# Gated mLSTM and HGRN token mixing with context and output projection

A Trainium2 kernel in Tile, and a series of changes to it. Each change is traced through the code, then its result is given.

The kernel normalises 256 context rows and 1024 token rows, projects them by `w_in`, runs four mLSTM heads and then eight HGRN heads, and projects the result by `w_out` with a gated residual and a layer norm. `weights` loads a block by DMA, copies it to `hi` on the scalar engine and subtracts on the vector engine to get `lo`; `mm3` then makes three matmuls per 128-row slice of the block into a PSUM bank. Generators registered by `side` advance at most one step per `tick` between groups of matmuls; `finish` drains one, and `chain` holds one back until others have left the list. PSUM has five `pj` banks, two `mx` banks and one `mx3` bank, and `prelude` leaves six context products in the five `pj` tiles and the `mx3` tile. Tile's dependency tracking and its slot releases order the engines.

## The inputs

The reference program's inputs, by name, type and shape:

~~~text
x: float32 [1, 1024, 2048]
c: float32 [1, 2048]
ctx: float32 [1, 256, 2048]
c_ctx: float32 [2048]
w_mod: float32 [1, 2048, 6144]
b_mod: float32 [1, 6144]
w_in: float32 [1, 2048, 10256]
conv_w: float32 [1, 3, 3, 2048]
conv_b: float32 [1, 2048]
hg_lb: float32 [2, 2, 1024]
ml_gate_b: float32 [1, 4, 4]
hg_norm_w: float32 [1, 1024]
ml_norm_w: float32 [1, 1024]
w_out: float32 [1, 2048, 2048]
ln_g: float32 [1, 2048]
ln_b: float32 [1, 2048]
~~~

## The kernel

This version passes the check below. Parts that the changes do not touch are left out, as marked.

~~~python
from contextlib import nullcontext
import numpy as np
import concourse.bacc as bacc
import concourse.bass as bass
import concourse.tile as tile
from concourse import mybir
from concourse.bass_utils import run_bass_kernel_spmd
F32 = mybir.dt.float32
F32R = mybir.dt.float32r
U8 = mybir.dt.uint8
AF = mybir.ActivationFunctionType
ALU = mybir.AluOpType
PSUM = bass.MemoryType.PSUM
DRAM = bass.MemoryType.DRAM
D = 2048
NT = 1024
NC = 256
KT = 16
P = 128
N_IN = 10256
HH = 8
MH = 4
CQ, CFF, CFB, CI, CZA = 0, 1024, 2048, 3072, 4096
CMQ, CMK, CMV, CMO, CMZ, CG = 5120, 6144, 7168, 8192, 9216, 10240
ALPHA = 2.0 ** 0.25
LN_EPS = 1e-5
NORM_EPS = 1e-6
GW = 64
PW = GW + 2
def view(t, off, dims):
    return bass.AP(t.tensor, t.offset + off, [list(t.ap[0])] + [list(d) for d in dims])
class Body:
    def __init__(self, tc, nc, a):
# ... lines 34 to 37 left out
        self.nmx = 0
        self.mx3 = False
    def nm(self, s):
        self.n += 1
        return f"{s}_{self.n}"
    def mx(self):
        self.nmx += 1
        tag, bufs = ("mx3", 1) if self.mx3 and self.nmx % 3 == 0 else ("mx", 2)
        return self.psm.tile([P, 512], F32, tag=tag, bufs=bufs, name=self.nm("mx"))
    def pj(self, shape):
        return self.psp.tile(shape, F32, tag="pj", name=self.nm("pj"))
    def side(self, gen):
        item = [gen, 0]
        self.sides.append(item)
        return item
    def advance(self, item):
        try:
            item[1] = next(item[0]) or 1
        except StopIteration:
            self.sides.remove(item)
    def tick(self):
        for item in list(self.sides):
            if item not in self.sides:
                continue
            item[1] -= 1
            if item[1] <= 0:
                self.advance(item)
    def finish(self, *items):
        for item in items:
            while item is not None and item in self.sides:
                self.advance(item)
    def run(self):
        tc = self.tc
        with tc.tile_pool(name="const", bufs=1) as self.cp, \
                tc.tile_pool(name="hts", bufs=1) as self.hp, \
                tc.tile_pool(name="wts", bufs=1) as self.wp, \
                tc.tile_pool(name="dr", bufs=1, space=DRAM) as self.dp:
            with tc.tile_pool(name="psp", bufs=5, space=PSUM) as self.psp, \
                    tc.tile_pool(name="psm", bufs=2, space=PSUM) as self.psm:
                self.setup()
                with tc.tile_pool(name="wgp", bufs=1) as self.gp:
                    with tc.tile_pool(name="ph1a", bufs=1) as self.mp:
                        self.prelude()
                    with tc.tile_pool(name="ph1", bufs=1) as self.mp:
                        self.phase_ctx()
                with tc.tile_pool(name="ph2", bufs=1) as self.mp:
                    self.phase_mlstm()
                with tc.tile_pool(name="ph3", bufs=1) as self.mp:
                    self.phase_hgrn()
            with tc.tile_pool(name="ph4", bufs=1) as self.mp, \
                    tc.tile_pool(name="pso", bufs=8, space=PSUM) as self.psp:
                self.phase_out()
    def setup(self):
        nc, a, cp, dp = self.nc, self.a, self.cp, self.dp
        self.ident = cp.tile([P, P], F32, name="ident")
        self.comb = cp.tile([P, 2], F32, name="comb")
        nc.gpsimd.dma_start(out=self.comb, in_=a["k_comb"])
        self.ones = cp.tile([P, 1], F32, name="ones")
        nc.vector.memset(self.ones, 1.0)
        self.nhalf = cp.tile([P, 8], F32, name="nhalf")
        nc.vector.memset(self.nhalf, -0.5)
        self.colv = cp.tile([P, P], F32, name="colv")
        self.cwt = cp.tile([P, 16, 9], F32, name="cwt")
        self.lb = cp.tile([P, 16], F32, name="lb")
        self.oml = cp.tile([P, 16], F32, name="oml")
        self.modc = cp.tile([P, 2, 16, 2], F32, name="modc")
        self.ccol = cp.tile([P, 16], F32, name="ccol")
        self.cols = cp.tile([P, 3, 8, 8], F32, name="gcols")
        self.gbias = cp.tile([64, 2], F32, name="gbias")
        nc.vector.memset(self.gbias, 0.0)
        gb = a["ml_gate_b"]
        for i in range(2):
            for d in range(2):
                nc.gpsimd.dma_start(out=self.gbias[d * 32:d * 32 + 4, i:i + 1],
                                    in_=gb[0:1, i * 2 + d, :].rearrange("o r -> r o"))
        self.m0 = cp.tile([64, 1], F32, name="m0")
        self.ctx_ws = cp.tile([P, 2, 8], F32, name="ctx_ws")
        self.d_y = dp.tile([2, D, NT], F32R, name="d_y")
        self.d_hs = dp.tile([HH, 2, P, P], F32, name="d_hs")
        self.d_ms = dp.tile([MH, 2, 2, P, 257], F32, name="d_ms")
        self.d_rows = dp.tile([2, 64, NT], F32, name="d_rows")
        self.d_dec = dp.tile([64, 8], F32, name="d_dec")
        self.d_gate = dp.tile([1, D], F32, name="d_gate")
        self.d_oz = dp.tile([1024, NT], F32, name="d_oz")
    def vectors(self):
        nc, a, mp = self.nc, self.a, self.mp
        r0 = mp.tile([P, P], F32, name="vec_r0")
# ... lines 125 to 132 left out
        r1 = mp.tile([P, P], F32, name="vec_r1")
# ... lines 134 to 137 left out
        self.colv1 = mp.tile([P, 32], F32, name="colv1")
# ... lines 139 to 148 left out
        m = mp.tile([P, 2, 8], F32, name="lb_m")
        e0 = mp.tile([P, 2, 8], F32, name="lb_e0")
        e1 = mp.tile([P, 2, 8], F32, name="lb_e1")
# ... lines 152 to 161 left out
    def weights(self, src, cols, k0, nk, deep=False, ahead=True, pool=None):
        nc = self.nc
        wd = sum(w for _, w in cols)
        with self.tc.high_priority() if ahead else nullcontext():
            parts = []
            n2 = nk // 2
            if deep:
                free = [f"hh0{i}" for i in range(8)] + [f"hl0{i}" for i in range(8)]
                n = self.wslot
                self.wslot += 1
                raw = self.hp.tile([P, nk, wd], F32, tag=free[n % 4], name=self.nm("wraw"))
                hi = self.hp.tile([P, nk, wd], F32R, tag=free[4 + n % 6], name=self.nm("whi"))
                lo = self.hp.tile([P, nk, wd], F32R, tag=free[10 + n % 6], name=self.nm("wlo"))
                (c0, w), = cols
                nc.sync.dma_start(out=raw, in_=src[k0 * P:(k0 + nk) * P, c0:c0 + w]
                                  .rearrange("(k p) n -> p k n", p=P))
                nc.scalar.copy(hi, raw)
                nc.vector.tensor_tensor(out=lo, in0=raw, in1=hi.bitcast(F32), op=ALU.subtract)
                return [(hi[:, i, :], lo[:, i, :]) for i in range(nk)]
            if pool is None:
                raw = self.wp.tile([P, nk, wd], F32, tag="wraw", bufs=2, name=self.nm("wraw"))
            else:
                raw = pool.tile([P, nk, wd], F32, tag="praw", bufs=6, name=self.nm("wraw"))
            off = 0
            for c0, w in cols:
                nc.sync.dma_start(out=raw[:, :, off:off + w], in_=src[k0 * P:(k0 + nk) * P, c0:c0 + w]
                                  .rearrange("(k p) n -> p k n", p=P))
                off += w
            for s in range(2):
                hi = self.wp.tile([P, n2, wd], F32R, tag="whi", bufs=5, name=self.nm("whi"))
                lo = self.wp.tile([P, n2, wd], F32R, tag="wlo", bufs=5, name=self.nm("wlo"))
                r = raw[:, s * n2:(s + 1) * n2, :]
                nc.scalar.copy(hi, r)
                nc.vector.tensor_tensor(out=lo, in0=r, in1=hi.bitcast(F32), op=ALU.subtract)
                parts += [(hi[:, i, :], lo[:, i, :]) for i in range(n2)]
        return parts
    def mm3(self, o, hi, lo, xh, xl, start, stop, wst):
        mm = self.nc.tensor.matmul
        if wst:
            mm(o, hi, xh, start=start, stop=False, skip_group_check=True)
            mm(o, hi, xl, start=False, stop=False, skip_group_check=True)
            mm(o, lo, xh, start=False, stop=stop, skip_group_check=True)
        else:
            mm(o, xh, hi, start=start, stop=False, skip_group_check=True)
            mm(o, xh, lo, start=False, stop=False, skip_group_check=True)
            mm(o, xl, hi, start=False, stop=stop, skip_group_check=True)
    def unit_a(self, c0, done, halves=(0, 1)):
        ps = {b: self.pj([P, 512]) for b in halves}
        for kg in range(2):
            parts = self.weights(self.a["w_in"], [(c0, P)], kg * 8, 8)
            for b in halves:
                for kk in range(8):
                    k = kg * 8 + kk
                    self.mm3(ps[b], *parts[kk], *self.xht(k, b), k == 0, k == KT - 1, True)
                    if kk == 3:
                        self.tick()
                if kg == 1:
                    done(b, ps[b])
                self.tick()
    def unit_b(self, cols, done):
        ps = [self.pj([P, 2, 256]) for _ in range(4)]
        for kg in range(4):
            parts = self.weights(self.a["w_in"], cols, kg * 4, 4)
            for b in range(4):
# ... lines 226 to 234 left out
                self.tick()
    def ctx_step(self, ps, kind, c0, kg):
        parts = self.weights(self.a["w_in"], [(c0, 256)], kg * 4, 4)
        for kk in range(4):
            self.ctx_mm(ps, kind, *parts[kk], kg * 4 + kk)
    def ctx_mm(self, ps, kind, hi, lo, k):
        xh, xl = self.cht(k)
        for j in range(2):
# ... lines 243 to 246 left out
            else:
                self.mm3(ps[:, j, :], hi, lo, xh[:, s], xl[:, s], first, last, False)
    def ctx_unit(self, kind, c0, done):
        ps = self.pj([P, 2, 256])
        for kg in range(4):
            self.ctx_step(ps, kind, c0, kg)
            if kg == 3:
                done(ps)
            self.tick()
    def cht(self, k):
        return self.cth[k // 2][:, k % 2, :], self.ctl[k // 2][:, k % 2, :]
    def xht(self, k, b):
        return self.hth[b][k // 2][:, k % 2, :], self.htl[b][k // 2][:, k % 2, :]
    def alloc_ht(self, b):
        self.hth[b] = [self.hp.tile([P, 2, 512], F32R, tag=f"hh{b}{k}", name=self.nm("hh")) for k in range(8)]
        self.htl[b] = [self.hp.tile([P, 2, 512], F32R, tag=f"hl{b}{k}", name=self.nm("hl")) for k in range(8)]
    def prelude(self):
        nc, a, mp = self.nc, self.a, self.mp
        cr = mp.tile([32, P], F32, name="c_rows")
        cs = mp.tile([32, P], F32, name="c_sig")
        with self.tc.high_priority():
# ... lines 268 to 274 left out
            ch = mp.tile([P, 16, 32], F32, name="c_pad32")
# ... lines 276 to 278 left out
        self.wg = self.gp.tile([P, 16, 32], F32R, name="wg")
        gr = mp.tile([P, 16, 16], F32, name="wg_raw")
        nc.scalar.dma_start(out=gr, in_=a["w_in"][:, CG:CG + 16].rearrange("(k p) n -> p k n", p=P))
        hi, lo = self.wg[:, :, 0:16], self.wg[:, :, 16:32]
        nc.scalar.copy(hi, gr)
        nc.vector.tensor_tensor(out=lo, in0=gr, in1=hi.bitcast(F32), op=ALU.subtract)
        units = [self.pj([P, 2, 256]) for _ in range(5)]
        units.append(self.psm.tile([P, 2, 256], F32, tag="mx3", bufs=1, name=self.nm("mx")))
        rows = self.adaln_cols(0, ch)
        self.vectors()
        self.hth, self.htl = [None, None], [None, None]
        self.alloc_ht(1)
        self.cth = [t[:, :, 256:512] for t in self.hth[1]]
        self.ctl = [t[:, :, 256:512] for t in self.htl[1]]
        xa = []
        for i in range(2):
            xt = [self.hp.tile([P, 1024], F32, tag=f"hh0{i * 2 + s}", name=self.nm("cx")) for s in range(2)]
            for s in range(2):
                nc.scalar.dma_start(out=xt[s], in_=a["ctx"][i * P:(i + 1) * P, s * 1024:(s + 1) * 1024])
            self.ln_norm(xt)
            xa.append(xt)
        for e in range(9):
            if 0 < e < 8:
                rows = self.adaln_cols(e, ch)
            for h in range(3 if e else 0):
                k0 = 2 * e - 2
                parts = self.weights(a["w_in"], [(CMK + h * 256, 256), (CMV + h * 256, 256)], k0, 2, ahead=False,
                                     pool=mp)
                for kk in range(2):
# ... lines 308 to 315 left out
    def adaln_cols(self, e, ch):
        nc, a, mp = self.nc, self.a, self.mp
        ps = self.mx()
        for kp in range(8):
            tag = (["hl0%d" % i for i in range(8)] + ["hh0%d" % i for i in range(4, 8)])[self.wslot % 12]
            self.wslot += 1
            raw = self.hp.tile([P, 2, 512], F32, tag=tag, name=self.nm("am_raw"))
# ... lines 323 to 332 left out
        rows = mp.tile([P, 512], F32, tag="mod_rows", bufs=2, name=self.nm("mod_rows"))
# ... lines 334 to 344 left out
    def gate_gen(self):
        nc, a, mp = self.nc, self.a, self.mp
        for u in range(8):
            acc = mp.tile([P, 256], F32, tag="m_bc", bufs=3, name=self.nm("gate_acc"))
            c0 = 2 * D + u * 256
            for kg in range(4):
                with self.tc.high_priority():
                    raw = self.wp.tile([P, 4, 256], F32, tag="wraw", bufs=2, name=self.nm("wraw"))
# ... lines 353 to 363 left out
            row = mp.tile([1, 256], F32, tag="m_bc", bufs=3, name=self.nm("gate_row"))
# ... lines 365 to 369 left out
    def ln_norm(self, xt):
        nc, mp = self.nc, self.mp
        st = mp.tile([P, 4, 6], F32, tag="ln_st", bufs=2, name=self.nm("ln_st"))
# ... lines 373 to 375 left out
        mv = mp.tile([P, 2], F32, tag="ln_mv", bufs=2, name=self.nm("ln_mv"))
        nc.vector.bn_aggr(out=mv, in_=st)
        rs = mp.tile([P, 1], F32, tag="ln_rs", bufs=2, name=self.nm("ln_rs"))
# ... lines 379 to 382 left out
    def ln_kp(self, xa, kp, which, hi, lo):
# ... lines 384 to 391 left out
        raw = mp.tile([P, 2, 256], F32, tag="h_raw", bufs=2, name=self.nm("h_raw"))
# ... lines 393 to 403 left out
    def lat_load(self, i, xa):
        nc, mp = self.nc, self.mp
        for j in range(2):
            xt = mp.tile([P, D], F32, tag="xt", bufs=2, name=self.nm("xt"))
            r0 = i * 256 + j * P
            nc.sync.dma_start(out=xt, in_=self.a["x"][r0:r0 + P, :])
            self.ln_norm([xt])
            xa.append([xt])
            yield
    def lat_gen(self, i, xa):
        b, o = i // 2, (i % 2) * 256
        for kp in range(8):
            self.ln_kp(xa, kp, 0, self.hth[b][kp][:, :, o:o + 256], self.htl[b][kp][:, :, o:o + 256])
            yield
    def gates_gen(self, banks, T, ctx):
        nc, mp = self.nc, self.mp
        V = nc.vector
        CH = 256 if ctx else P
        nch = T // CH
        step = min(T, 512)
        if ctx:
            t6 = [mp.tile([64, T], F32, tag="c_kdt", bufs=6, name=self.nm("g")) for i in range(6)]
        else:
            big = [mp.tile([64, 2, T], F32, tag=t, name=self.nm("g")) for t in ("m_kt", "m_v", "m_kh")]
            t6 = [b[:, i, :] for b in big for i in range(2)]
        li, lf, t1, t2, b, m = t6
        selg = mp.tile([32, 2, 64], F32, tag="selg", name=self.nm("selg"))
        nc.gpsimd.dma_start(out=selg, in_=self.a["k_sel"])
        for bi, ps in enumerate(banks):
            gs = mp.tile([32, 512], F32, tag="g_sb" if ctx else "m_t1", bufs=1 if ctx else 2, name=self.nm("g_sb"))
# ... lines 434 to 465 left out
        nml = mp.tile([64, nch], F32, tag="g_nml", name=self.nm("g_nml"))
# ... lines 467 to 484 left out
        mpv = mp.tile([64, nch], F32, tag="g_mp", name=self.nm("g_mp"))
        V.tensor_copy(mpv[:, 0:1], self.m0)
        V.tensor_copy(mpv[:, 1:nch], mv[:, 0:nch - 1, CH - 1])
        dec = mp.tile([64, nch], F32, tag="g_dec", name=self.nm("g_dec"))
# ... lines 489 to 511 left out
    def gates_mm(self, b):
        ps = self.pj([P, 512])
        for k in range(KT):
            xh, xl = self.xht(k, b)
            self.nc.tensor.matmul(ps[0:32, :], self.wg[:, k, :], xh, start=(k == 0), stop=False)
            self.nc.tensor.matmul(ps[0:32, :], self.wg[:, k, :], xl, start=False, stop=(k == KT - 1))
            if k % 6 == 5:
                self.tick()
        return ps
    def phase_ctx(self):
        nc = self.nc
        self.alloc_ht(0)
        gp = self.mx()
        for k in range(KT):
            xh, xl = self.cht(k)
            nc.tensor.matmul(gp[0:32, 0:256], self.wg[:, k, :], xh, start=(k == 0), stop=False)
            nc.tensor.matmul(gp[0:32, 0:256], self.wg[:, k, :], xl, start=False, stop=(k == KT - 1))
        g = self.side(self.gates_gen([gp], NC, True))
        ks, vs = {}, {}
        prev = {}
        def k_done(h):
            def f(ps):
                gen = self.ctx_k(h, ps)
                ks[h] = self.side(self.chain([prev[h - 1]], gen) if h > 1 else gen)
            return f
        def v_done(h):
            def f(ps):
                prev[h + 1] = self.side(self.chain([i for i in (g, ks[h], prev.get(h)) if i], self.ctx_v(h, ps)))
                if h == 2:
                    self.side(self.chain([prev[3]], self.mx3_gen()))
            return f
        for h in range(3):
            k_done(h)(self.first[h * 2])
            v_done(h)(self.first[h * 2 + 1])
            self.tick()
        xa = [[] for _ in range(4)]
        lat = [self.side(self.chain([], self.lat_load(0, xa[0]), self.lat_gen(0, xa[0])))]
        self.ctx_unit("a", CMK + 3 * 256, k_done(3))
        self.ctx_unit("b", CMV + 3 * 256, v_done(3))
        self.kds = {}
        fs = []
        for h in range(0, HH, 2):
            if h == 2:
                self.finish(*lat)
                lat = [self.side(self.chain([], self.lat_load(1, xa[1]), self.lat_gen(1, xa[1]),
                                            self.lat_load(2, xa[2]), self.lat_gen(2, xa[2]),
                                            self.lat_load(3, xa[3])))]
            self.ctx_unit("a", CFF + h * P, lambda ps, h=h: fs.append(self.side(self.ctx_f(h, 0, ps))))
            self.ctx_unit("a", CFB + h * P, lambda ps, h=h: fs.append(self.side(self.ctx_f(h, 1, ps))))
            def i_done(ps, h=h):
                self.finish(*fs)
                fs.clear()
                fs.append(self.side(self.ctx_i(h, ps)))
            self.ctx_unit("b", CI + h * P, i_done)
        self.finish(*lat)
        lat = self.side(self.lat_gen(3, xa[3]))
        gb0 = self.gates_mm(0)
        self.finish(*fs)
        self.early = {}
        for c0 in (CMQ, CMQ + P, CMK):
            self.unit_a(c0, lambda b, ps, c0=c0: self.early.__setitem__(c0, ps), (0,))
        self.finish(lat)
        self.gbanks = [gb0, self.gates_mm(1)]
    def mx3_gen(self):
        self.mx3 = True
        yield
    def ctx_k(self, h, ps):
        nc, mp = self.nc, self.mp
        V = nc.vector
        kk = mp.tile([P, 2, NC], F32, tag="c_k", name=self.nm("c_k"))
        for j in range(2):
            ch = 8 + h * 2 + j
            pad = mp.tile([P, NC + 2], F32, tag="c_pad", bufs=2, name=self.nm("c_pad"))
            V.memset(pad[:, 0:1], 0.0)
            V.memset(pad[:, NC + 1:NC + 2], 0.0)
            nc.scalar.copy(pad[:, 1:NC + 1], ps[:, j, :])
            acc = mp.tile([P, NC], F32, tag="c_acc", name=self.nm("c_acc"))
            V.tensor_scalar(out=acc, in0=pad[:, 0:NC], scalar1=self.cwt[:, ch, 3:4],
                            scalar2=self.colv[:, 48 + ch:49 + ch], op0=ALU.mult, op1=ALU.add)
            for tap in (1, 2):
                V.scalar_tensor_tensor(out=acc, in0=pad[:, tap:tap + NC], scalar=self.cwt[:, ch, 3 + tap:4 + tap],
                                       in1=acc, op0=ALU.mult, op1=ALU.add)
            sg = mp.tile([P, NC], F32, tag="c_sg", name=self.nm("c_sg"))
            nc.scalar.activation(out=sg, in_=acc, func=AF.Sigmoid)
            V.scalar_tensor_tensor(out=kk[:, j, :], in0=acc, scalar=1.0 / 16.0, in1=sg,
                                   op0=ALU.mult, op1=ALU.mult)
            yield
        yield
        kt = mp.tile([P, 2, 256], F32, tag="c_kt", bufs=2, name=self.nm("c_kt"))
        self.c_kt = getattr(self, "c_kt", {})
        self.c_kt[h] = kt
        pt = self.mx()
        for c in range(2):
            for j in range(2):
                nc.tensor.transpose(pt[:, (c * 2 + j) * P:(c * 2 + j + 1) * P],
                                    kk[:, j, c * P:(c + 1) * P], self.ident)
        nc.scalar.copy(kt, pt.rearrange("p (c n) -> p c n", n=256))
    def ctx_v(self, h, psv):
        nc, mp = self.nc, self.mp
        kt = self.c_kt[h]
        for d in range(2):
            vw = mp.tile([P, 2, 257], F32, tag="c_vw", bufs=2, name=self.nm("c_vw"))
            for c in range(2):
                col = self.ctx_ws[:, c, d * 4 + h:d * 4 + h + 1]
                nc.vector.tensor_scalar(out=vw[:, c, 0:256], in0=psv[:, c, :], scalar1=col,
                                        scalar2=None, op0=ALU.mult)
                nc.vector.tensor_copy(vw[:, c, 256:257], col)
            yield
            for j in range(2):
                pu = self.mx()
                for c in range(2):
                    nc.tensor.matmul(pu[:, 0:257], kt[:, c, j * P:(j + 1) * P], vw[:, c, :],
                                     start=(c == 0), stop=(c == 1))
                st = mp.tile([P, 257], F32, tag="c_st", bufs=2, name=self.nm("c_st"))
                nc.scalar.copy(st, pu[:, 0:257])
                nc.gpsimd.dma_start(out=self.d_ms[h, d, j], in_=st)
                yield
    def ctx_f(self, h, d, ps):
        nc, mp = self.nc, self.mp
        V = nc.vector
        for j in range(2):
            hc = d * 8 + h + j
            f = mp.tile([P, NC], F32, tag="c_f", bufs=2, name=self.nm("c_f"))
            nc.scalar.activation(out=f, in_=ps[:, j, :], func=AF.Sigmoid)
            V.tensor_scalar(out=f, in0=f, scalar1=self.oml[:, hc:hc + 1], scalar2=self.lb[:, hc:hc + 1],
                            op0=ALU.mult, op1=ALU.add)
            pr = mp.tile([P, NC + 1], F32, tag="c_pr", name=self.nm("c_pr"))
            one = 0 if d == 1 else NC
            V.memset(pr[:, one:one + 1], 1.0)
            if d == 1:
                V.tensor_tensor_scan(out=pr[:, 1:NC + 1], data0=f, data1=f, initial=1.0,
                                     op0=ALU.mult, op1=ALU.min)
                ex = pr[:, 0:NC]
            else:
                rf = view(f, NC - 1, [[-1, NC]])
                V.tensor_tensor_scan(out=view(pr, NC - 1, [[-1, NC]]), data0=rf, data1=rf,
                                     initial=1.0, op0=ALU.mult, op1=ALU.min)
                ex = pr[:, 1:NC + 1]
            kd = mp.tile([P, NC], F32, tag="c_kd", bufs=2, name=self.nm("c_kd"))
            V.tensor_scalar(out=kd, in0=f, scalar1=-1.0, scalar2=1.0, op0=ALU.mult, op1=ALU.add)
            V.tensor_tensor(out=kd, in0=kd, in1=ex, op=ALU.mult)
            yield
            pt = self.mx()
            for c in range(2):
                nc.tensor.transpose(pt[:, c * P:(c + 1) * P], kd[:, c * P:(c + 1) * P], self.ident)
            kt = mp.tile([P, 2, P], F32, tag="c_kdt", bufs=6, name=self.nm("c_kdt"))
            nc.scalar.copy(kt, pt[:, 0:256].rearrange("p (c n) -> p c n", n=P))
            self.kds[h + j, d] = kt
    def ctx_i(self, h, psv):
        nc, mp = self.nc, self.mp
        v = mp.tile([P, 2, 256], F32, tag="c_v", name=self.nm("c_v"))
        nc.scalar.copy(v, psv)
        yield
        for j in range(2):
            pu = self.mx()
            for d in range(2):
                for c in range(2):
                    nc.tensor.matmul(pu[:, d * P:(d + 1) * P], self.kds[h + j, d][:, c, :],
                                     v[:, c, j * P:(j + 1) * P], start=(c == 0), stop=(c == 1))
            st = mp.tile([P, 2, P], F32, tag="c_hst", name=self.nm("c_hst"))
            nc.scalar.copy(st, pu[:, 0:256].rearrange("p (d n) -> p d n", n=P))
            nc.gpsimd.dma_start(out=self.d_hs[h + j].rearrange("d p n -> p d n"), in_=st)
            yield
    def phase_mlstm(self):
        nc, mp = self.nc, self.mp
        self.mbias = mp.tile([P, 2, P], F32, name="mbias")
        nc.gpsimd.dma_start(out=self.mbias, in_=self.a["k_mbias"])
        self.tail = None
        for h in range(MH):
            self.mlstm_head(h)
            if h == 0:
                self.gside = self.side(self.gate_gen())
        self.finish(self.tail)
        self.finish(self.gside)
    def mlstm_head(self, h):
# ... lines 687 to 689 left out
        def alloc(which):
            if which not in st:
                st[which] = mp.tile([P, 2, NT], F32, tag=("m_q", "m_kh")[which], name=self.nm("m_qk"))
            return st[which]
        def qk(which, j):
            pads = {}
            def done(b, ps):
                if not pads:
                    self.finish(*convs)
                    if which == 0 and j == 0:
                        self.finish(self.tail)
                    pad = mp.tile([P, 18, PW], F32, tag="m_pad", name=self.nm("m_pad"))
                    pads[0] = pad
                    nc.gpsimd.memset(pad[:, 0, :], 0.0)
                    nc.gpsimd.memset(pad[:, 17, :], 0.0)
                    nc.gpsimd.memset(view(pad, PW, [[PW, 16], [PW - 1, 2]]), 0.0)
                pad = pads[0]
                nc.scalar.copy(pad[:, 1 + b * 8:9 + b * 8, 1:65], ps.rearrange("p (r w) -> p r w", w=GW))
                pads[b + 1] = True
                if len(pads) == 3:
                    convs[:] = [self.side(self.conv_gen(which, h * 2 + j, j, pad, alloc(which)))]
# ... lines 711 to 729 left out
        v1 = mp.tile([P, 8, 257], F32, tag="m_v", name=self.nm("m_v"))
# ... lines 731 to 734 left out
        hs = mp.tile([P, 8, 256], F32, tag="m_kh", name=self.nm("m_h"))
        sw = self.side(self.sweep_gen(h, st, v1, hs))
        def o_done(so):
            def done(b, ps):
                so[b] = mp.tile([P, 512], F32, tag="m_t1", bufs=2, name=self.nm("m_so"))
                nc.scalar.activation(out=so[b], in_=ps, func=AF.Sigmoid)
            return done
        def z_done(so, r0):
            def done(b, ps):
                V = nc.vector
                t = mp.tile([P, 512], F32, tag="m_t2", name=self.nm("m_sz"))
                nc.scalar.activation(out=t, in_=ps, func=AF.Sigmoid)
                V.tensor_tensor(out=t, in0=t, in1=ps, op=ALU.mult)
                V.tensor_tensor(out=so[b], in0=so[b], in1=t, op=ALU.mult)
                nc.gpsimd.dma_start(out=self.d_oz[r0:r0 + P, b * 512:(b + 1) * 512], in_=so[b])
# ... lines 750 to 755 left out
        self.tail = self.side(self.my_gen(h, hs))
    def chain(self, items, *gens):
        for it in list(items):
            while it in self.sides:
                yield
        yield
        for gen in gens:
            yield from gen
    def conv_gen(self, which, ch, j, pad, dst):
        nc, mp = self.nc, self.mp
        V = nc.vector
        ch = which * 8 + ch
        for hb in range(2):
            acc = mp.tile([P, 8, GW], F32, tag="m_t1", bufs=2, name=self.nm("m_acc"))
# ... lines 770 to 780 left out
            sg = mp.tile([P, 8, GW], F32, tag="m_t2", name=self.nm("m_sg"))
# ... lines 782 to 786 left out
    def scores_gen(self, st):
        nc, mp = self.nc, self.mp
        q, k = st[0], st[1]
        sc = mp.tile([P, 8, P], F32, tag="m_pad", name=self.nm("m_sc"))
        kt = mp.tile([P, 8, 256], F32, tag="m_kt", name=self.nm("m_kt"))
# ... lines 792 to 810 left out
    def sweep_gen(self, h, st, v1, hs):
        nc, mp = self.nc, self.mp
        V = nc.vector
        q, sc, kt = st[0], st["sc"], st["kt"]
        cn, dec = [], []
        for d in range(2):
            t = mp.tile([P, 2, 257], F32, tag=f"m_cn{d}", name=self.nm("m_cn"))
            nc.gpsimd.dma_start(out=t, in_=self.d_ms[h, d].rearrange("j p n -> p j n"))
            cn.append(t)
            t = mp.tile([P, 8], F32, tag=f"m_dec{d}", name=self.nm("m_dec"))
            nc.gpsimd.dma_start(out=t, in_=self.d_dec[d * 32 + h:d * 32 + h + 1, :].to_broadcast([P, 8]))
            dec.append(t)
        def prep(step, d):
            c = step if d == 0 else 7 - step
            ci = d * 4 + h
            bc = mp.tile([P, 2, P], F32, tag="m_bc", bufs=3, name=self.nm("m_bc"))
# ... lines 827 to 829 left out
            w = mp.tile([P, P], F32, tag="m_w", bufs=2, name=self.nm("m_w"))
# ... lines 831 to 834 left out
            qs = mp.tile([P, 2, P], F32, tag="m_qs", bufs=2, name=self.nm("m_qs"))
# ... lines 836 to 838 left out
            if step < 7:
                vw = mp.tile([P, 257], F32, tag="m_vw", bufs=2, name=self.nm("m_vw"))
                nc.scalar.activation(out=vw, in_=v1[:, c, :], func=AF.Copy, scale=self.cols[:, 1, c, ci:ci + 1])
            return c, w, qs, vw
        def norm(c):
            s = mp.tile([P, 6], F32, tag="m_st", bufs=2, name=self.nm("m_st"))
            V.bn_stats(out=s, in_=hs[:, c, :])
            mv = mp.tile([P, 2], F32, tag="m_mv", bufs=2, name=self.nm("m_mv"))
            V.bn_aggr(out=mv, in_=s)
            rs = mp.tile([P, 1], F32, tag="m_rs", bufs=2, name=self.nm("m_rs"))
# ... lines 849 to 856 left out
        for i, (step, d) in enumerate(seq):
# ... lines 858 to 873 left out
            r_ = mp.tile([P, 1], F32, tag="m_r", bufs=2, name=self.nm("m_r"))
# ... lines 875 to 888 left out
    def put_y(self, pt, scale, gate, yt, r0, g, tag, n):
# ... lines 890 to 892 left out
        for i in range(2):
            hl.append(mp.tile([P, 512], F32R, tag=tag, bufs=n, name=self.nm("yhl")))
# ... lines 895 to 898 left out
    def my_gen(self, h, hs):
        nc, mp = self.nc, self.mp
        for j in range(2):
            for g in range(2):
                r0 = h * 256 + j * P
                gt = mp.tile([P, 512], F32, tag="m_t2", name=self.nm("m_gt"))
# ... lines 905 to 910 left out
    def phase_hgrn(self):
        nc, mp = self.nc, self.mp
        self.lvl = mp.tile([P, 5, 32], U8, name="lvl")
        lf = mp.tile([P, 5, 32], F32, tag="h_sc", name="lvl_f")
        nc.gpsimd.dma_start(out=lf, in_=self.a["k_lvl"])
        nc.gpsimd.tensor_copy(out=self.lvl, in_=lf)
        self.tail = None
        for h in range(HH):
            self.hgrn_head(h)
        self.finish(self.tail)
    def hgrn_head(self, h):
        nc, mp = self.nc, self.mp
        V = nc.vector
        T = NT
        st = {}
        def q_done(b, ps):
            if b == 0:
                self.finish(self.tail)
                st["qq"] = mp.tile([P, 2, T], F32, tag="h_qq", name=self.nm("h_qq"))
                st["kk"] = mp.tile([P, 2, T], F32, tag="h_kk", name=self.nm("h_kk"))
                st["ff"] = mp.tile([P, 2, T], F32, tag="h_ff", name=self.nm("h_ff"))
            sg = mp.tile([P, 512], F32, tag="h_t1", bufs=2, name=self.nm("h_sg"))
            nc.scalar.activation(out=sg, in_=ps, func=AF.Sigmoid)
            V.tensor_tensor(out=st["qq"][:, 0, b * 512:(b + 1) * 512], in0=ps, in1=sg, op=ALU.mult)
        def f_done(d):
            hc = d * 8 + h
            def done(b, ps):
                s = slice(b * 512, (b + 1) * 512)
                fv = st["ff"][:, 1 - d, s]
                nc.scalar.activation(out=fv, in_=ps, func=AF.Sigmoid)
                V.tensor_scalar(out=fv, in0=fv, scalar1=self.oml[:, hc:hc + 1],
                                scalar2=self.lb[:, hc:hc + 1], op0=ALU.mult, op1=ALU.add)
                V.tensor_scalar(out=st["kk"][:, d, s], in0=fv, scalar1=-1.0, scalar2=1.0,
                                op0=ALU.mult, op1=ALU.add)
# ... lines 945 to 949 left out
        v = mp.tile([P, 8, P], F32, tag="h_v", name=self.nm("h_v"))
        vt = mp.tile([P, T], F32, tag="h_z", name=self.nm("h_vt"))
        turns = []
        def i_done(b, ps):
            nc.scalar.copy(vt[:, b * 512:(b + 1) * 512], ps)
            turns.append(self.side(self.v_gen(v, vt, b)))
        self.unit_a(CI + h * P, i_done)
        zt = []
        def z_done(b, ps):
            if not zt:
                self.finish(*turns)
                zt.append(mp.tile([P, T], F32, tag="h_z", name=self.nm("h_z")))
# ... lines 962 to 974 left out
    def levels_gen(self, st):
        nc, mp = self.nc, self.mp
        V = nc.vector
        T = NT
        qq, kk, ff = st["qq"], st["kk"], st["ff"]
        sc = mp.tile([P, T], F32, tag="h_sc", name=self.nm("h_sc"))
        st["sc"] = sc
        def kmix(lv, g):
            B = 1 << lv
            km = mp.tile([P, 512], F32, tag="h_t2", bufs=3, name=self.nm("h_km"))
# ... lines 985 to 987 left out
        TW, NQ = 32, 4
        scd = mp.tile([P, 8, TW], F32, tag="h_scd", name=self.nm("h_scd"))
# ... lines 990 to 1001 left out
        for g in range(2):
            s = slice(g * 512, (g + 1) * 512)
            ks = mp.tile([P, 512], F32, tag="h_t1", bufs=2, name=self.nm("h_ks"))
# ... lines 1005 to 1015 left out
        for lv in range(7):
            B = 1 << lv
# ... lines 1018 to 1057 left out
    def hout_gen(self, h, st, v, zt):
        nc, mp = self.nc, self.mp
        V = nc.vector
        T = NT
        qq, kk, ff, sc = st["qq"], st["kk"], st["ff"], st["sc"]
        S = []
        for d in range(2):
            sa = mp.tile([P, 8, P], F32, tag=f"h_S{d}", name=self.nm("h_S"))
# ... lines 1066 to 1095 left out
        for g in range(2):
            po = pos[g]
            ss = mp.tile([P, 4], F32, tag="h_ss", bufs=2, name=self.nm("h_ss"))
            y = mp.tile([P, 4, P], F32, tag="h_t1", bufs=2, name=self.nm("h_y"))
# ... lines 1100 to 1108 left out
        for g in range(2):
# ... lines 1110 to 1112 left out
            yt = mp.tile([P, 512], F32, tag="h_t1", bufs=2, name=self.nm("yt"))
            self.put_y(pt, self.colv[:, 64 + h:65 + h], zt[:, g * 512:(g + 1) * 512], yt, h * P, g, "h_t2", 3)
            yield
    def phase_out(self):
        nc, a, mp = self.nc, self.a, self.mp
        self.yh = [[None] * 8 for _ in range(2)]
        self.yl = [[None] * 8 for _ in range(2)]
        self.order = [4, 5, 6, 7, 0, 1, 2, 3]
        for b in range(2):
            for i, kp in enumerate(self.order):
                hi = self.hp.tile([P, 2, 512], F32R, tag=f"hh{b}{i}", name=self.nm("yh"))
                lo = self.hp.tile([P, 2, 512], F32R, tag=f"hl{b}{i}", name=self.nm("yl"))
                for p, t in ((0, hi), (1, lo)):
                    nc.gpsimd.dma_start(out=t, in_=self.d_y[p, kp * 256:(kp + 1) * 256, b * 512:(b + 1) * 512]
                                      .rearrange("(k p) t -> p k t", p=P))
                self.yh[b][kp], self.yl[b][kp] = hi, lo
        for t0, n in ((0, 4), (4, 2), (6, 2)):
            self.out_group(t0, n, t0 == 6)
    def out_group(self, t0, n, last):
        nc, a, mp = self.nc, self.a, self.mp
        V = nc.vector
        wd, nu = 512, D // 512
        res = [mp.tile([P, D], F32, tag="res", bufs=4, name=self.nm("res")) for _ in range(n)]
        for i in range(n):
            nc.scalar.dma_start(out=res[i], in_=a["x"][(t0 + i) * P:(t0 + i + 1) * P, :])
        st = [mp.tile([P, nu, 6], F32, tag="o_st", bufs=4, name=self.nm("o_st")) for _ in range(n)]
        if n == 2 and not last:
            self.lng = mp.tile([P, D], F32, tag="res", bufs=4, name=self.nm("lng"))
            self.lnb = mp.tile([P, D], F32, tag="res", bufs=4, name=self.nm("lnb"))
            nc.gpsimd.dma_start(out=self.lng, in_=a["ln_g"].to_broadcast([P, D]))
            nc.gpsimd.dma_start(out=self.lnb, in_=a["ln_b"].to_broadcast([P, D]))
        for u in range(nu):
            c0 = u * wd
            gb = mp.tile([P, wd], F32, tag="o_gb", bufs=2, name=self.nm("o_gb"))
            nc.gpsimd.dma_start(out=gb, in_=self.d_gate[:, c0:c0 + wd].to_broadcast([P, wd]))
            def evac(i, p, u=u, c0=c0, gb=gb):
                rv = res[i][:, c0:c0 + wd]
                t = mp.tile([P, wd], F32, tag="o_t", bufs=2, name=self.nm("o_t"))
                V.tensor_tensor(out=t, in0=p, in1=gb, op=ALU.mult)
                V.scalar_tensor_tensor(out=rv, in0=rv, scalar=ALPHA, in1=t, op0=ALU.mult, op1=ALU.add)
                V.bn_stats(out=st[i][:, u, :], in_=rv)
                if last and u == nu - 1:
                    self.out_norm(t0, n, last, res, st, nu, (i,))
            self.out_unit(t0, n, c0, wd, evac, last and u == nu - 1)
        if not last:
            self.out_norm(t0, n, last, res, st, nu, range(n))
    def out_norm(self, t0, n, last, res, st, nu, tiles):
        nc, a, mp = self.nc, self.a, self.mp
        V = nc.vector
        mvs = {}
        for i in tiles:
            mv = mp.tile([P, 2], F32, tag="o_mv", bufs=4, name=self.nm("o_mv"))
            V.bn_aggr(out=mv, in_=st[i][:, 0:nu, :])
            rs = mp.tile([P, 1], F32, tag="o_rs", bufs=4, name=self.nm("o_rs"))
# ... lines 1167 to 1169 left out
        for q in range(4):
# ... lines 1171 to 1173 left out
            else:
                lg = mp.tile([P, 512], F32, tag="o_g", bufs=2, name=self.nm("lng"))
                lb = mp.tile([P, 512], F32, tag="o_b", bufs=2, name=self.nm("lnb"))
                nc.gpsimd.dma_start(out=lg, in_=a["ln_g"][:, s].to_broadcast([P, 512]))
                nc.gpsimd.dma_start(out=lb, in_=a["ln_b"][:, s].to_broadcast([P, 512]))
            for i in tiles:
                mv, rs = mvs[i]
                rv = res[i][:, s]
                if last and i == 1 and q == 0:
                    nb = mp.tile([P, 1], F32, tag="o_nb", name=self.nm("o_nb"))
                    V.tensor_scalar(out=nb, in0=mv[:, 0:1], scalar1=rs, scalar2=-1.0, op0=ALU.mult, op1=ALU.mult)
                    nc.scalar.activation(out=rv, in_=rv, func=AF.Identity, scale=rs, bias=nb)
                    nc.gpsimd.tensor_tensor(out=rv, in0=rv, in1=lg, op=ALU.mult)
                    nc.gpsimd.tensor_tensor(out=rv, in0=rv, in1=lb, op=ALU.add)
                else:
                    V.scalar_tensor_tensor(out=rv, in0=rv, scalar=mv[:, 0:1], in1=lg,
                                           op0=ALU.subtract, op1=ALU.mult)
                    V.scalar_tensor_tensor(out=rv, in0=rv, scalar=rs, in1=lb, op0=ALU.mult, op1=ALU.add)
                r0 = (t0 + i) * P
                if last:
                    (nc.sync if i and q else nc.scalar).dma_start(out=a["out"][r0:r0 + P, s], in_=rv)
                elif q == 3:
                    nc.scalar.dma_start(out=a["out"][r0:r0 + P, :], in_=res[i])
    def out_unit(self, t0, n, c0, wd, done, stagger):
        banks = [self.pj([P, wd]) for _ in range(n)]
        ks_all = [k for kp in self.order for k in (2 * kp, 2 * kp + 1)]
        ng = KT // 2
        parts = {}
        steps = [(kg, b) for kg in range(ng) for b in range(n)]
        if stagger:
            steps = steps[:n * (ng - 5)] + [(kg, b) for b in range(n) for kg in range(ng - 5, ng)]
        for kg, b in steps:
            ks = ks_all[kg * 2:kg * 2 + 2]
            if kg not in parts:
                parts[kg] = self.weights(self.a["w_out"], [(c0, wd)], ks[0], 2, t0 >= 4)
            t = (t0 + b) * P
            for kk, k in enumerate(ks):
                yh = self.yh[t // 512][k // 2][:, k % 2, t % 512:t % 512 + P]
                yl = self.yl[t // 512][k // 2][:, k % 2, t % 512:t % 512 + P]
                self.mm3(banks[b], *parts[kg][kk], yh, yl, k == ks_all[0], k == ks_all[-1], False)
            if kg == ng - 1:
                done(b, banks[b])
def constants():
    ident = np.eye(P, dtype=np.float32)
    s = np.arange(P)[:, None]
    t = np.arange(P)[None, :]
    s0, t0 = s % 32, t[:, 0:32]
    lvl = np.stack([((s0 // (2 * B) == t0 // (2 * B)) & (s0 // B != t0 // B)) for B in (1, 2, 4, 8, 16)],
                   axis=1).astype(np.float32)
    mb = np.stack([np.where(s <= t, 0.0, -1e30), np.where(s >= t, 0.0, -1e30)], axis=1).astype(np.float32)
    comb = np.zeros((P, 2), np.float32)
    comb[0::32, 0] = 1.0
    comb[1::32, 1] = 1.0
    sel = np.zeros((32, 2, 64), np.float32)
    for i in range(2):
        for d in range(2):
            for r in range(4):
                sel[(i * 2 + d) * 4 + r, i, d * 32 + r] = 1.0
                sel[16 + (i * 2 + d) * 4 + r, i, d * 32 + r] = 1.0
    return {"k_ident": ident, "k_lvl": lvl, "k_mbias": mb, "k_comb": comb, "k_sel": sel}
def body(tc, nc, **a):
    Body(tc, nc, a).run()
_CONST = constants()
_SHAPES = {"x": (NT, D), "c": (1, D), "ctx": (NC, D), "c_ctx": (D,), "w_mod": (D, 3 * D), "b_mod": (1, 3 * D),
           "w_in": (D, N_IN), "conv_w": (1, 3, 3, D), "conv_b": (1, D), "hg_lb": (2, 2, 1024),
           "ml_gate_b": (1, 4, 4), "hg_norm_w": (1, 1024), "ml_norm_w": (1, 1024), "w_out": (D, D),
           "ln_g": (1, D), "ln_b": (1, D)}
def kernel(**inputs):
    arrays = {n: np.ascontiguousarray(np.asarray(inputs[n]).reshape(s)) for n, s in _SHAPES.items()}
    arrays.update(_CONST)
    nc = bacc.Bacc("TRN2", target_bir_lowering=False, num_devices=1, dynamic_dma_scratch_size=8192)
    aps = {}
    feed = {}
    for n, v in arrays.items():
        dn = f"in_{n}_dram"
        aps[n] = nc.dram_tensor(dn, v.shape, mybir.dt.from_np(v.dtype), kind="ExternalInput").ap()
        feed[dn] = v
    aps["out"] = nc.dram_tensor("out_0_dram", (NT, D), F32, kind="ExternalOutput").ap()
    with tile.TileContext(nc) as tc:
        body(tc, nc, **aps)
    if not nc.is_finalized():
        nc.finalize()
    r = run_bass_kernel_spmd(nc, [feed], core_ids=[0])
    return np.asarray(r.results[0]["out_0_dram"]).reshape(1, NT, D)
~~~

## The check

Each version is built for the chip and then run in the instruction-level simulator with its race detector on. The run must end, and the outputs must be finite and agree with the reference within bounds. A version can fail by a data race (a PSUM bank conflict among them), a semaphore race, a deadlock, NaN or inf, wrong values, a read of memory that it has not written, or a refusal by the build. The simulator fills memory that was never written with NaN and refuses most reads of bytes that still belong to an earlier tile. Tile gives a tile its slot at its first write; tiles of one tag take their slots in the order in which the code first writes them, while other ready work may be reordered; a deadlock over slots is found when the kernel is built.

## Change 1, to the kernel above

~~~diff
--- before.py
+++ after.py
@@ -188,8 +188,8 @@
                                   .rearrange("(k p) n -> p k n", p=P))
                 off += w
             for s in range(2):
-                hi = self.wp.tile([P, n2, wd], F32R, tag="whi", bufs=5, name=self.nm("whi"))
-                lo = self.wp.tile([P, n2, wd], F32R, tag="wlo", bufs=5, name=self.nm("wlo"))
+                hi = self.wp.tile([P, n2, wd], F32R, tag="whi", bufs=3, name=self.nm("whi"))
+                lo = self.wp.tile([P, n2, wd], F32R, tag="wlo", bufs=3, name=self.nm("wlo"))
                 r = raw[:, s * n2:(s + 1) * n2, :]
                 nc.scalar.copy(hi, r)
                 nc.vector.tensor_tensor(out=lo, in0=r, in1=hi.bitcast(F32), op=ALU.subtract)
@@ -521,6 +521,7 @@
     def phase_ctx(self):
         nc = self.nc
         self.alloc_ht(0)
+        self.mx3 = True
         gp = self.mx()
         for k in range(KT):
             xh, xl = self.cht(k)
@@ -531,14 +532,11 @@
         prev = {}
         def k_done(h):
             def f(ps):
-                gen = self.ctx_k(h, ps)
-                ks[h] = self.side(self.chain([prev[h - 1]], gen) if h > 1 else gen)
+                ks[h] = self.side(self.ctx_k(h, ps))
             return f
         def v_done(h):
             def f(ps):
                 prev[h + 1] = self.side(self.chain([i for i in (g, ks[h], prev.get(h)) if i], self.ctx_v(h, ps)))
-                if h == 2:
-                    self.side(self.chain([prev[3]], self.mx3_gen()))
             return f
         for h in range(3):
             k_done(h)(self.first[h * 2])
@@ -572,9 +570,6 @@
             self.unit_a(c0, lambda b, ps, c0=c0: self.early.__setitem__(c0, ps), (0,))
         self.finish(lat)
         self.gbanks = [gb0, self.gates_mm(1)]
-    def mx3_gen(self):
-        self.mx3 = True
-        yield
     def ctx_k(self, h, ps):
         nc, mp = self.nc, self.mp
         V = nc.vector
@@ -1241,7 +1236,7 @@
 def kernel(**inputs):
     arrays = {n: np.ascontiguousarray(np.asarray(inputs[n]).reshape(s)) for n, s in _SHAPES.items()}
     arrays.update(_CONST)
-    nc = bacc.Bacc("TRN2", target_bir_lowering=False, num_devices=1, dynamic_dma_scratch_size=8192)
+    nc = bacc.Bacc("TRN2", target_bir_lowering=False, num_devices=1)
     aps = {}
     feed = {}
     for n, v in arrays.items():
~~~

The change sets `self.mx3` at the start of `phase_ctx`, removes `mx3_gen`, unchains `ctx_k`, cuts `whi` and `wlo` to three buffers, and uses the default DMA scratch. Two things are to be checked: whether every `mx3` tile can get its slot while `self.first[5]` awaits `ctx_v(2)`, and whether the two `c_kt` slots can be freed in the order in which `ctx_k` writes them.

The last entry of `units` in `prelude` takes `tag="mx3", bufs=1` and becomes `self.first[5]`; `ctx_v(2)` reads it as `psv` for both `d`. `self.nmx` grows by one per request, so with `self.mx3` true one of any three consecutive requests takes `mx3`. `gp` asks first, `ctx_k(0)` asks for `pt` at the fourth tick and `ctx_k(1)` at the fifth. `lat` has not reached `lat_gen`, so only `g` can ask in between. One of these requests therefore waits for the single `mx3` slot.

`ctx_v(2)` needs each of them. `gp` and `g` serve the weights `self.ctx_ws`, for which `v_done` chains on `g`. The `pt` tiles of heads 0 and 1 feed the matmuls that free the two `c_vw` slots, and head 2's first `vw` is that tag's fifth tile. The slot's holder and its claimant wait for each other.

`ctx_k(2)`, now unchained, writes a third `kt` at the sixth tick, while `ctx_v(0)` has yet to issue its last read of the first. Its copy into that `kt` has to wait for the read, but the deadlock does not need this wait, because the `mx3` claim falls within the first five ticks.

Verdict: it deadlocks.

Result: the version deadlocked.

~~~text
DeadlockException: Deadlock detected!
Tile mx_286_1589 (needed by I-1590, InstMatmult from kernel.py::437) is waiting for a slot of tag 'mx3' of pool 'psm' (bufs=1); all of that tag's slots are held by mx_7_130.
Tile xt_518_2766 (needed by I-2767, InstDMACopy from kernel.py::409) is waiting for a slot of tag 'xt' of pool 'ph1' (bufs=2); all of that tag's slots are held by xt_324_1764, xt_336_1822.
Tile c_kt_334_1815 (needed by I-1821, InstTensorCopy from kernel.py::603) is waiting for a slot of tag 'c_kt' of pool 'ph1' (bufs=2); all of that tag's slots are held by c_kt_311_1698, c_kt_322_1757.
Tile c_pr_475_2538 (needed by I-2539, InstMemset from kernel.py::635) is waiting for a slot of tag 'c_pr' of pool 'ph1' (bufs=1); all of that tag's slots are held by c_pr_464_2489.
[cut]
~~~

## Change 2, to the kernel above

This one passes the check and is taken as given; a later change starts from it.

~~~diff
--- before.py
+++ after.py
@@ -35,15 +35,11 @@
         self.n = 0
         self.sides = []
         self.wslot = 0
-        self.nmx = 0
-        self.mx3 = False
     def nm(self, s):
         self.n += 1
         return f"{s}_{self.n}"
     def mx(self):
-        self.nmx += 1
-        tag, bufs = ("mx3", 1) if self.mx3 and self.nmx % 3 == 0 else ("mx", 2)
-        return self.psm.tile([P, 512], F32, tag=tag, bufs=bufs, name=self.nm("mx"))
+        return self.psm.tile([P, 512], F32, tag="mx", name=self.nm("mx"))
     def pj(self, shape):
         return self.psp.tile(shape, F32, tag="pj", name=self.nm("pj"))
     def side(self, gen):
@@ -188,8 +184,8 @@
                                   .rearrange("(k p) n -> p k n", p=P))
                 off += w
             for s in range(2):
-                hi = self.wp.tile([P, n2, wd], F32R, tag="whi", bufs=5, name=self.nm("whi"))
-                lo = self.wp.tile([P, n2, wd], F32R, tag="wlo", bufs=5, name=self.nm("wlo"))
+                hi = self.wp.tile([P, n2, wd], F32R, tag="whi", bufs=3, name=self.nm("whi"))
+                lo = self.wp.tile([P, n2, wd], F32R, tag="wlo", bufs=3, name=self.nm("wlo"))
                 r = raw[:, s * n2:(s + 1) * n2, :]
                 nc.scalar.copy(hi, r)
                 nc.vector.tensor_tensor(out=lo, in0=r, in1=hi.bitcast(F32), op=ALU.subtract)
@@ -1241,7 +1237,7 @@
 def kernel(**inputs):
     arrays = {n: np.ascontiguousarray(np.asarray(inputs[n]).reshape(s)) for n, s in _SHAPES.items()}
     arrays.update(_CONST)
-    nc = bacc.Bacc("TRN2", target_bir_lowering=False, num_devices=1, dynamic_dma_scratch_size=8192)
+    nc = bacc.Bacc("TRN2", target_bir_lowering=False, num_devices=1)
     aps = {}
     feed = {}
     for n, v in arrays.items():
~~~

## Change 3, on top of change 2

~~~diff
--- before.py
+++ after.py
@@ -35,11 +35,15 @@
         self.n = 0
         self.sides = []
         self.wslot = 0
+        self.nmx = 0
+        self.mx3 = False
     def nm(self, s):
         self.n += 1
         return f"{s}_{self.n}"
     def mx(self):
-        return self.psm.tile([P, 512], F32, tag="mx", name=self.nm("mx"))
+        self.nmx += 1
+        tag, bufs = ("mx3", 1) if self.mx3 and self.nmx % 3 == 0 else ("mx", 2)
+        return self.psm.tile([P, 512], F32, tag=tag, bufs=bufs, name=self.nm("mx"))
     def pj(self, shape):
         return self.psp.tile(shape, F32, tag="pj", name=self.nm("pj"))
     def side(self, gen):
@@ -517,6 +521,7 @@
     def phase_ctx(self):
         nc = self.nc
         self.alloc_ht(0)
+        self.mx3 = True
         gp = self.mx()
         for k in range(KT):
             xh, xl = self.cht(k)
~~~

The change restores the counter in `mx()` that sends every third request to `mx3`, and sets `self.mx3` at the start of `phase_ctx`. Two things are to be checked: whether no work that `ctx_v(2)` must follow needs the `mx3` slot while `self.first[5]` holds it, and whether tiles on the two `mx` slots can be freed in the order in which they are written.

`prelude` gives the one `mx3` slot to the sixth product, `self.first[5]`, and its readers are the `tensor_scalar` calls of `ctx_v(2)`. With `self.mx3` true from the start, each request whose count divides by three takes `mx3`. The phase asks first for `gp`. `ctx_k(0)` has three yields before `pt`, so it asks at the fourth tick; `ctx_k(1)`, registered one tick later, asks at the fifth. `lat` is only entering `lat_load`, so any request in between comes from `g`. Three or more consecutive requests include one for `mx3`, and its one slot is held.

Whichever it is, `ctx_v(2)` depends on it. `gp` and `g` serve `self.ctx_ws`, the factor of `psv`, and `v_done` chains on `g`. A `pt` of head 0 or 1 fills the `kt` whose matmuls release a `c_vw` slot; there are two, and head 2's first `vw` is the fifth tile.

On the `mx` slots `pt` and `pu` add no circle: they are filled and copied out between two yields, and `ctx_k(2)` follows `ctx_v(0)`. The circle stays closed: `mx3` awaits `ctx_v(2)`, which awaits the tile asking for `mx3`.

Verdict: it deadlocks.

Result: the version deadlocked.

~~~text
DeadlockException: Deadlock detected!
Tile mx_286_1589 (needed by I-1590, InstMatmult from kernel.py::437) is waiting for a slot of tag 'mx3' of pool 'psm' (bufs=1); all of that tag's slots are held by mx_7_130.
Tile xt_518_2766 (needed by I-2767, InstDMACopy from kernel.py::409) is waiting for a slot of tag 'xt' of pool 'ph1' (bufs=2); all of that tag's slots are held by xt_317_1741, xt_327_1792.
Tile c_acc_488_2614 (needed by I-2615, InstTensorScalarPtr from kernel.py::590) is waiting for a slot of tag 'c_acc' of pool 'ph1' (bufs=1); all of that tag's slots are held by c_acc_476_2558.
Tile c_k_474_2553 (needed by I-2564, InstTensorScalarPtr from kernel.py::597) is waiting for a slot of tag 'c_k' of pool 'ph1' (bufs=1); all of that tag's slots are held by c_k_398_2188.
[cut]
~~~

## Change 4, to the kernel above

~~~diff
--- before.py
+++ after.py
@@ -71,21 +71,20 @@
         with tc.tile_pool(name="const", bufs=1) as self.cp, \
                 tc.tile_pool(name="hts", bufs=1) as self.hp, \
                 tc.tile_pool(name="wts", bufs=1) as self.wp, \
+                tc.tile_pool(name="psp", bufs=5, space=PSUM) as self.psp, \
+                tc.tile_pool(name="psm", bufs=2, space=PSUM) as self.psm, \
                 tc.tile_pool(name="dr", bufs=1, space=DRAM) as self.dp:
-            with tc.tile_pool(name="psp", bufs=5, space=PSUM) as self.psp, \
-                    tc.tile_pool(name="psm", bufs=2, space=PSUM) as self.psm:
-                self.setup()
-                with tc.tile_pool(name="wgp", bufs=1) as self.gp:
-                    with tc.tile_pool(name="ph1a", bufs=1) as self.mp:
-                        self.prelude()
-                    with tc.tile_pool(name="ph1", bufs=1) as self.mp:
-                        self.phase_ctx()
-                with tc.tile_pool(name="ph2", bufs=1) as self.mp:
-                    self.phase_mlstm()
-                with tc.tile_pool(name="ph3", bufs=1) as self.mp:
-                    self.phase_hgrn()
-            with tc.tile_pool(name="ph4", bufs=1) as self.mp, \
-                    tc.tile_pool(name="pso", bufs=8, space=PSUM) as self.psp:
+            self.setup()
+            with tc.tile_pool(name="wgp", bufs=1) as self.gp:
+                with tc.tile_pool(name="ph1a", bufs=1) as self.mp:
+                    self.prelude()
+                with tc.tile_pool(name="ph1", bufs=1) as self.mp:
+                    self.phase_ctx()
+            with tc.tile_pool(name="ph2", bufs=1) as self.mp:
+                self.phase_mlstm()
+            with tc.tile_pool(name="ph3", bufs=1) as self.mp:
+                self.phase_hgrn()
+            with tc.tile_pool(name="ph4", bufs=1) as self.mp:
                 self.phase_out()
     def setup(self):
         nc, a, cp, dp = self.nc, self.a, self.cp, self.dp
~~~

The change keeps the PSUM pools `psp` and `psm` open for the whole run and removes `pso`, so `phase_out` draws its `pj` banks from five slots instead of eight. Two things are to be checked: whether the banks of successive `out_unit` calls can be freed in write order with five slots, and whether every `pj` tile of the earlier phases is released before `phase_out` needs its slot.

`out_unit` asks for `n` tiles by `self.pj([P, wd])`, with `n` 4, 2 and 2; 512 fp32 values fill one 2 KiB bank. Five `pj`, two `mx` and one `mx3` slot make the eight banks, and the removed `pso` asks for none. With `n` 4 the steps run `kg` outermost, so four accumulations are open in four banks. At `kg` 7, `done` is `evac`, whose `tensor_tensor` is the only read of the bank. All four reads precede the next unit's matmuls in the code. That unit's first bank takes the fifth slot and its other three follow the releases of banks 0, 1 and 2. `evac` needs `gb`, `o_t`, `res` and `st`, none of which waits for a later bank. The staggered unit holds only two.

In the HGRN phase `q_done`, `f_done` and `i_done` read `ps` inside the callback, and `phase_hgrn` ends with `self.finish(self.tail)`. `out_unit` calls no `tick`, so no side advances during its matmuls. Accesses to the earlier `pj` tiles therefore stand ahead of `phase_out` and depend on none of its tiles, so their slots are released to it.

Verdict: it passes the check.

Result: the version passed the check.
